# A change to a kernel

A Trainium2 kernel in raw Bass for eight cores. Each change is traced through the code before it is run; then its result is given, and at the end why.

## The inputs

From the reference program:

~~~python
D_MODEL = 1024
BATCH = 4
SEQ = 8192
DEPTH = 1
HEAD_DIM = 64
ATTN_HEADS = 8
KV_HEADS = 2
Q_PER_KV = ATTN_HEADS // KV_HEADS
WINDOW = 128
BLOCK = 128
ATTN_WIDTH = ATTN_HEADS * HEAD_DIM
KV_WIDTH = KV_HEADS * HEAD_DIM
POOL_WINDOWS = (2, 4, 8, 16)
POOL_GROUPS = len(POOL_WINDOWS)
POOL_WIDTH = D_MODEL - ATTN_WIDTH
POOL_GROUP_DIM = POOL_WIDTH // POOL_GROUPS
MIX_WIDTH = ATTN_WIDTH + POOL_WIDTH
IN_WIDTH = ATTN_WIDTH + 2 * KV_WIDTH + POOL_WIDTH
D_FF = ((8 * D_MODEL // 3 + 127) // 128) * 128
N_MOD = 9
ALPHA = (2.0 * DEPTH) ** 0.25
BETA = (8.0 * DEPTH) ** -0.25
LN_EPS = 1e-5
NEG_INF = -1e30
kernel_name = "hybrid_swa_sink_pool_macaron_deepnorm_adaln"
def setup_inputs(seed: int = 0) -> dict:
    key = jax.random.key(seed)
    ks = jax.random.split(key, 24)
    L, D, F = DEPTH, D_MODEL, D_FF
    nrm = lambda k, shape, s: jax.random.normal(k, shape, jnp.float32) * s
    col_scale = jnp.concatenate([
        jnp.ones((ATTN_WIDTH + KV_WIDTH,), jnp.float32),
        jnp.full((KV_WIDTH + POOL_WIDTH,), BETA, jnp.float32)])
    return {
        "x": nrm(ks[0], (BATCH, SEQ, D), 1.0),
        "c": nrm(ks[1], (BATCH, D), 1.0),
        "w_ada": nrm(ks[2], (L, D, N_MOD * D), 0.5 * D ** -0.5),
        "b_ada": nrm(ks[3], (L, N_MOD * D), 0.02),
        "ffn1_w_gate": nrm(ks[4], (L, D, F), D ** -0.5),
        "ffn1_w_up": nrm(ks[5], (L, D, F), BETA * D ** -0.5),
        "ffn1_w_down": nrm(ks[6], (L, F, D), BETA * F ** -0.5),
        "ln1_g": 1.0 + nrm(ks[7], (L, D), 0.02),
        "ln1_b": nrm(ks[8], (L, D), 0.02),
        "w_in": nrm(ks[9], (L, D, IN_WIDTH), D ** -0.5) * col_scale,
        "attn_sinks": nrm(ks[10], (L, ATTN_HEADS), 0.5),
        "pool_w_mix": nrm(ks[11], (L, POOL_GROUPS, POOL_GROUP_DIM, POOL_GROUP_DIM), POOL_GROUP_DIM ** -0.5),
        "pool_scale": 1.0 + nrm(ks[12], (L, POOL_WIDTH), 0.1),
        "w_out": nrm(ks[13], (L, MIX_WIDTH, D), BETA * MIX_WIDTH ** -0.5),
        "ln2_g": 1.0 + nrm(ks[14], (L, D), 0.02),
        "ln2_b": nrm(ks[15], (L, D), 0.02),
        "ffn2_w_gate": nrm(ks[16], (L, D, F), D ** -0.5),
        "ffn2_w_up": nrm(ks[17], (L, D, F), BETA * D ** -0.5),
        "ffn2_w_down": nrm(ks[18], (L, F, D), BETA * F ** -0.5),
        "ln3_g": 1.0 + nrm(ks[19], (L, D), 0.02),
        "ln3_b": nrm(ks[20], (L, D), 0.02),
    }
~~~

## The kernel

This version passes the check below. Parts that the changes do not touch are left out, as marked.

~~~python
import numpy as np
import ml_dtypes
from contextlib import ExitStack
import concourse.bass as bass
import concourse.mybir as mybir
from concourse.bass_utils import run_bass_kernel_spmd
F32 = mybir.dt.float32
BF16 = mybir.dt.bfloat16
ALU = mybir.AluOpType
AF = mybir.ActivationFunctionType
D = 1024
FF = 2816
NFC = 22
SEQ = 8192
NOWN = 32
NBLK = 33
TOK_OWN = 4096
ALPHA = 2.0 ** 0.25
LN_EPS = 1e-5
EPS_POST = LN_EPS / (ALPHA * ALPHA)
POOL_WINDOWS = (2, 4, 8, 16)
PG = 2048
NPAGE = 33
GSC = (0.5 / ALPHA, 1.0 / ALPHA, 0.5 / ALPHA)
TILES0 = [[4 * t + i for i in range(4)] for t in range(6)] + [[24 + 3 * t + i for i in range(3)] for t in range(3)]
TILES1 = [[4 * t + i for i in range(4)] for t in range(8)]
MIX_TILES = [[4 * t + 1 + j for j in range(4)] for t in range(8)]
MODS = range(2, 8)
DOT_FC = (3, 4, 7, 8, 11, 12, 15, 16)
class Tally:
    def __init__(self, nc, es, known):
        self.nc, self.es, self.known = nc, es, known
        self.sem, self.value, self.now = {}, {}, {}
    def named(self, name):
        if name not in self.sem:
            self.sem[name] = self.es.enter_context(self.nc.semaphore("s_" + name))
            self.value[name] = 0
        return self.sem[name]
    def up(self, name, key=None, by=1):
        s = self.named(name)
        self.value[name] += by
        assert (name, key) not in self.now, (name, key)
        self.now[name, key] = self.value[name]
        return s, by
    def at(self, name, key=None):
        s = self.named(name)
        return s, (self.known[name, key] if self.known else 1)
class Banks:
    def __init__(self):
        self.stamp, self.clock, self.taken = [0] * 8, 0, [[] for _ in range(8)]
    def pick(self, n):
        best = None
        for b in range(0, 8, n):
            key = max(self.stamp[b:b + n]) + (4 if n == 1 and self.stamp[b] >= 0 and self.stamp[b ^ 1] >= 0 else 0)
            if min(self.stamp[b:b + n]) >= 0 and (best is None or key < best[0]):
                best = (key, b)
        for i in range(best[1], best[1] + n):
            self.stamp[i] = -1
        return best[1]
    def give(self, b, n, *events):
        self.clock += 1
        for i in range(b, b + n):
            self.stamp[i] = self.clock
            self.taken[i] = list(events)
def gu_page(f, fc):
    return fc if f == 0 else (11 + fc if fc < 8 else 14 + fc if fc < 19 else fc)
def dn_page(f, fc):
    return 22 + fc // 2 if f == 0 else fc // 2
def dn_off(f, fc):
    return (22 * PG if f == 0 else 0) + fc * D
def row_steps(f, t, fc):
    tiles = TILES0 if f == 0 else TILES1
    if t + 1 == len(tiles) or (f == 0 and t == 1):
        return []
    first, step = (10, 3) if (f, t) == (0, 0) else (8, 3) if (f, t) == (1, 0) else (5, 4)
    j, ph = divmod(fc - first, step)
    return [("r%d" % (ph + 1), tiles[t + 1][j])] if fc >= first and ph < 2 and j < len(tiles[t + 1]) else []
# ... lines 78 to 90 left out
def down_steps(f, t, b, h):
    blks = (TILES0 if f == 0 else TILES1)[t]
    if f == 1:
        return ([("p3", blks[b - 1])] if b else []) if h == 0 else [("p1", blks[b]), ("p2", blks[b])]
    if h == 0:
        return [("p3", blks[b - 1]), ("p4", blks[b - 1])] if b else []
    if t == len(TILES0) - 1 and b == len(blks) - 1:
        return [("p5", blks[b - 1]), ("p6", blks[b - 1])]
    return [("p5", blks[b - 1]), ("p1", blks[b]), ("p6", blks[b - 1]), ("p2", blks[b])] if b else [("p1", blks[b]), ("p2", blks[b])]
def seam_steps(n):
    return {0: [("p1", 32), ("p2", 32)], 1: [("p3", 32), ("p4", 32)], 2: [("p5", 32), ("p6", 32)]}.get(n, [])
def row_slot(j):
    return 4 - j % 2
def row_ends(blks):
    return [[b for j, b in enumerate(blks) if j % 2 == i][-1] for i in range(2)]
def stat_slot(f, blk, second):
    if (f, blk) == (0, 32):
        return 6 + second
    k = [b.index(blk) for b in (TILES0 if f == 0 else TILES1) if blk in b][0]
    return 2 * (k % 2) + second
def mix_slot(n):
    return (n + 3) % 5
def e_slot(n):
    return n % 2 + (2 if n < 2 else 0)
def raw_slot(T):
    return min(T, 1) + 2
PLAN = [([("k", 4)], [("q", 0), ("q", 1)]), ([("q", 2), ("q", 3)], []), ([("v", 0)], [("v", 1)]), ([("v", 2)], [("v", 3)])]
CASTS = {n: [("g", (n + 4) % 17)] for n in range(15)}
CASTS.update({20: [("g", 17)], 23: [("g", 2)], 25: [("g", 3)], 24: [("g", 18)], 26: [("g", 21)], 28: [("d", i) for i in range(5)], 30: [("g", 19)],
              31: [("g", 20), ("d", 9), ("d", 10)]})
def build_program():
    known, spot = {}, {}
    build_once(known, spot)
    return build_once(known, spot)
def build_once(known, spot):
    nc = bass.Bass("TRN2", target_bir_lowering=False)
    def din(name, shape, dt=F32):
        return nc.dram_tensor(name, list(shape), dt, kind="ExternalInput").ap()
# ... lines 129 to 133 left out
    wdn_d = [din(f"wdn{f}", [NFC, 128, D]) for f in range(2)]
    lng_d = [din(f"lng{i}", [1, D]) for i in range(3)]
    lnb_d = [din(f"lnb{i}", [1, D]) for i in range(3)]
    w_in_d = din("w_in", [128, 8 * 1280])
    w_out_d = din("w_out", [8, 128, D])
    wmixT_d = din("wmixT", [128, 4 * 128])
    small_d = din("small", [128, 9])
    ident_d = din("ident", [128, 128], BF16)
    masks_d = din("masks", [128, 3 * 128], BF16)
    amat_d = din("amat", [128, 12 * 128], BF16)
    out_c = nc.dram_tensor("out_c", [NOWN, 128, D], F32, kind="ExternalOutput").ap()
    scr_x1 = nc.dram_tensor("scr_x1", [NBLK, 128, D], F32).ap()
    scr_x2 = nc.dram_tensor("scr_x2", [NOWN, 128, D], F32).ap()
    scr_n = [nc.dram_tensor(f"scr_n{i}", [NBLK, 128, D], BF16).ap() for i in range(3)]
    scr_g = [nc.dram_tensor(f"scr_g{i}", [1, D], F32).ap() for i in range(3)]
    with ExitStack() as es:
        tally = Tally(nc, es, known)
        up, at = tally.up, tally.at
        bank = Banks()
        def sb(name, shape, dt=F32):
            return es.enter_context(nc.sbuf_tensor("t_" + name, list(shape), dt))
        W = sb("W", [128, NPAGE * PG], BF16)
# ... lines 156 to 173 left out
        mhalf = sb("mhalf", [128, 1])
        mv = sb("mv", [128, 8, 2])
        rs = sb("rs", [128, 8, 2])
        ps = es.enter_context(nc.psum_tensor("ps", [128, 8, 512], F32))
        aT = aTt[:].rearrange("p (f n) -> p f n", n=512)
        nrow = [nn[:, i * D:(i + 1) * D] for i in range(3)]
        nwide = nn[:, 0:2 * D].bitcast(F32)
        def turned(v):
            return v.rearrange("p (j k n) -> p k j n", j=4, n=32)
        def pair(b):
            return ps[:, b:b + 2, :].rearrange("p a n -> p (a n)")
        def page(p, n=1):
            return W[:, p * PG:(p + n) * PG]
        AO = 5120
        E_v = [v.rearrange("p (j k n) -> p j k n", j=2, k=2)
               for v in [aTt[:, AO + i * 2048:AO + 2048 + i * 2048] for i in range(2)] + [page(17), page(18)]]
        attn_v = [aTt[:, 9216 + i * 512:9728 + i * 512].rearrange("p (c n) -> p c n", n=128) for i in range(2)]
        pool_v = [aTt[:, 10240 + i * 512:10752 + i * 512].rearrange("p (c n) -> p c n", n=128) for i in range(2)]
        vp = W[:, 9 * PG:9 * PG + 6 * 640].rearrange("p (s n) -> p s n", n=640)
        kT = W[:, 19 * PG:19 * PG + 1024].rearrange("p (s n) -> p s n", n=128)
        amat = W[:, 20 * PG:20 * PG + 1536].rearrange("p (s n) -> p s n", n=128)
        masks = W[:, 20 * PG + 1536:20 * PG + 1920].rearrange("p (s n) -> p s n", n=128)
        qT = [page(21).rearrange("p (c n) -> p c n", n=512), nn[:, 0:2 * D].rearrange("p (c n) -> p c n", n=512)]
        win_v = page(0, 5).rearrange("p (k n) -> p k n", n=1280)
        wo_v = page(5, 4).rearrange("p (c n) -> p c n", n=D)
        den = sgt[:].rearrange("p a n -> p (a n)").bitcast(F32)
        x0_v = [aTt[:, 11264 - 2048 * (i + 1):11264 - 2048 * i].bitcast(F32) for i in range(4)]
        n0_v = [nrow[0], nrow[1], nrow[2], aTt[:, 0:D]]
        stage = [page(17 + j).bitcast(F32) for j in range(16)]
        x2_v = [page(p).bitcast(F32) for p in (31, 32)]
        H = [v.rearrange("p (g k n) -> p g k n", k=8, n=32) for v in (hT[:], nrow[2], page(11, 2), page(13, 2))]
        halo = W[:, 19 * PG + 1024:20 * PG].rearrange("p (k n) -> p k n", k=8)
        mixed_v = [v.rearrange("p (k n) -> p k n", k=8) for v in (page(15, 2), page(11, 2), hT[:], aTt[:, 0:4096])]
        def mod_v(T):
            return halo if T < 0 else mixed_v[T if T < 2 else 2 + T % 2]
        gspot = [(lng[:], "lng"), (lnb[:], "lnb"), (gate[:], "gate"), (nwide, "nwide")]
        last0 = len(TILES0) - 1
        def tensor(e):
            def take(n):
                b = bank.pick(n)
                for name, key in bank.taken[b] + (bank.taken[b + 1] if n == 2 and bank.taken[b + 1] != bank.taken[b] else []):
                    e.wait_ge(*at(name, key))
                return b
            def gateup(f, t, fc, T, rows_wait=None):
# ... lines 218 to 228 left out
                else:
                    for gu in range(2):
                        for kc in range(8):
                            o = p * PG + gu * 1024 + kc * 128
                            ins = e.matmul(ps[:, b + gu, 0:T], lhsT=W[:, o:o + 128], rhs=H[0][:, 0:T // 32, kc, :], start=(kc == 0), stop=(kc == 7))
                ins.then_inc(*up("gateup", (f, t, fc)))
                bank.give(b, 2, ("act", (f, t, fc)))
            def down(f, b, h, k, lo, hi):
                for fc in range(lo, hi):
                    o = dn_off(f, fc) + h * 512
                    ins = e.matmul(ps[:, k, :], lhsT=aT[:, fc, b * 128:(b + 1) * 128], rhs=W[:, o:o + 512], start=(fc == 0), stop=(fc == NFC - 1))
                return ins
            def proj_qk(T, c, nb=4):
                b = take(1)
                spot["qk", T, c] = b
                if c == 4 and T < 1:
                    e.wait_ge(*at("w_in"))
                if c == 4:
                    if T > 0:
                        e.wait_ge(*at("h_act", ("mix", T, 7 if T == 1 else 6)))
                        if T > 1:
                            e.wait_ge(*at("h_dve", ("mix", T, 7)))
                    else:
                        e.wait_ge(*(at("h_dve", ("mix", T, 7)) if T < 0 else at("h_act", ("mix", T, 7))))
                n = nb * 128
                for kc in range(8):
                    ins = e.matmul(ps[:, b, 0:n], lhsT=win_v[:, kc, c * 128:(c + 1) * 128], rhs=mod_v(T)[:, kc, :], start=(kc == 0), stop=(kc == 7))
                ins.then_inc(*up("proj", (T, c)))
                bank.give(b, 1, ("qk", (T, c)))
            def proj_v(T, j, blk):
                b = take(2)
                spot["v", blk] = b
                for kc in range(8):
                    for h in range(2):
                        ins = e.matmul(ps[:, b + h, 0:320], lhsT=mod_v(T)[:, kc, j * 128:(j + 1) * 128], rhs=win_v[:, kc, 640 + h * 320:960 + h * 320],
                                       start=(kc == 0), stop=(kc == 7))
                ins.then_inc(*up("values", blk))
                bank.give(b, 2, ("vcopy", blk))
            def scores(n):
# ... lines 268 to 272 left out
                for jj in range(2):
                    sl = (n - 1 + jj) % 8
                    b = take(2)
                    spot["sc", n, jj] = b
                    for kv in range(2):
                        ins = e.matmul(ps[:, b + kv, :].rearrange("p (c q) -> p c q", c=4), lhsT=kT[kv * 64:(kv + 1) * 64, sl, :],
                                       rhs=qT[qb][kv * 64:(kv + 1) * 64, :, (n % 4) * 128:(n % 4 + 1) * 128], start=True, stop=True)
                    ins.then_inc(*up("scores", (n, jj)))
                    bank.give(b, 2, ("exp", (n, jj)))
            def attend(n):
                gb, ie = n + 1, e_slot(n)
                sp_, sc_ = (gb - 1) % 6, gb % 6
                b = take(2)
                spot["at", n] = b
                e.wait_ge(*at("mask", (n, 1)))
                for jj in range(2):
                    for kv in range(2):
                        ins = e.matmul(ps[kv * 64:(kv + 1) * 64, b + 1, :], lhsT=ones[:], rhs=E_v[ie][:, jj, kv, :], start=(jj == 0), stop=(jj == 1))
                ins.then_inc(*up("denom", n))
                e.wait_ge(*at("vcopy", gb))
                for jj, sl in ((0, sp_), (1, sc_)):
                    for kv in range(2):
                        ins = e.matmul(ps[kv * 64:(kv + 1) * 64, b, :], lhsT=vp[:, sl, kv * 64:(kv + 1) * 64], rhs=E_v[ie][:, jj, kv, :],
                                       start=(jj == 0), stop=(jj == 1))
                ins.then_inc(*up("numer", n))
                b2 = take(1)
                spot["pool", n] = b2
                if n == 0:
                    e.wait_ge(*at("mix_ld", "masks"))
                a0 = 8 if n == 0 else 4
                for g in range(4):
                    e.matmul(ps[:, b2, g * 128:(g + 1) * 128], lhsT=vp[:, sp_, 128 + g * 128:256 + g * 128], rhs=amat[:, g, :], start=True, stop=False)
                    ins = e.matmul(ps[:, b2, g * 128:(g + 1) * 128], lhsT=vp[:, sc_, 128 + g * 128:256 + g * 128], rhs=amat[:, a0 + g, :],
                                   start=False, stop=True)
                ins.then_inc(*up("pools", n))
                bank.give(b2, 1, ("pcopy", n))
                bank.give(b, 2, ("attn", n))
            def mix_out(n):
                b = take(2)
                spot["out", n] = b
                e.wait_ge(*at("pcopy", n))
                e.wait_ge(*at("attn", n))
                if n == 0:
                    e.wait_ge(*at("fold", 7))
                for h in range(2):
                    for c in range(8):
                        l = attn_v[n % 2][:, c, :] if c < 4 else pool_v[n % 2][:, c - 4, :]
                        ins = e.matmul(ps[:, b + h, :], lhsT=l, rhs=wo_v[:, c, h * 512:(h + 1) * 512], start=(c == 0), stop=(c == 7))
                ins.then_inc(*up("mixed", n))
                bank.give(b, 2, ("resid", ("mix", n)))
            def fold(c):
                b = take(2)
                spot["fold", c] = b
                if c == 0:
                    e.wait_ge(*at("wmix", 3))
                e.wait_ge(*at(f"xld{c % 3}", ("fold", c)))
                for h in range(2):
                    ins = e.matmul(ps[:, b + h, :], lhsT=xs[3][:, c * 128:(c + 1) * 128], rhs=xs[c % 3][:, h * 512:(h + 1) * 512], start=True, stop=True)
                ins.then_inc(*up("folded", c))
                bank.give(b, 2, ("fold", c))
            def seam(b, h):
                if (b, h) == (0, 0):
                    proj_qk(-1, 4, 1)
                    proj_v(-1, 0, 0)
                    proj_qk(0, 4)
                elif (b, h) == (0, 1):
                    proj_qk(0, 0)
                    proj_qk(0, 1)
                elif (b, h) == (1, 0):
                    proj_qk(0, 2)
                    proj_qk(0, 3)
                    proj_v(0, 0, 1)
                elif (b, h) == (1, 1):
                    scores(0)
                    proj_v(0, 1, 2)
                elif (b, h) == (2, 0):
                    scores(1)
                    proj_v(0, 2, 3)
            e.wait_ge(*at("const", "small"))
            e.wait_ge(*at("rows0", 3))
            for q in range(2):
# ... lines 354 to 356 left out
                for j in range(4):
                    kc = 4 * q + j
                    for i in range(4):
                        ins = e.transpose(out=tv[:, j, i * 128:(i + 1) * 128], in_=n0_v[i][:, kc * 128:(kc + 1) * 128], identity=ident[:])
                ins.then_inc(*up("turned", q))
                bank.give(b, 2, ("h_act", ("ffn", 0, 0, 4 * q + 1)), ("h_dve", ("ffn", 0, 0, 4 * q + 3)))
            for f, tiles in ((0, TILES0), (1, TILES1)):
# ... lines 364 to 431 left out
        def scalar(e):
            def silu(f, t, fc):
                T = len((TILES0 if f == 0 else TILES1)[t]) * 128
                i, b = fc % 2, spot.get(("gu", f, t, fc), 0)
                e.wait_ge(*at("gateup", (f, t, fc)))
                if fc >= 2:
                    e.wait_ge(*at("act", (f, t, fc - 2)))
                elif t:
                    e.wait_ge(*at("act", (f, t - 1, NFC - 2 + fc)))
                e.activation(out=sgt[:, i, 0:T], in_=ps[:, b, 0:T], func=AF.Silu).then_inc(*up("silu", (f, t, fc)))
            def modulate(stage, mi, hb, nb, kcs):
                for kc in kcs:
                    v = H[hb][:, 0:4 * nb, kc, :]
                    e.wait_ge(*at(f"hT{hb}", stage + (3,)))
                    e.activation(out=v, in_=v, func=AF.Identity, scale=msc[:, 3 * mi + 1, kc:kc + 1],
                                 bias=msc[:, 3 * mi, kc:kc + 1]).then_inc(*up("h_act", stage + (kc,)))
            def mix_modulate(T, kcs):
                k = raw_slot(T)
                e.wait_ge(*at(f"hT{k}", ("mix", T, 3)))
                if T == 2:
                    e.wait_ge(*at("gateup", (0, last0, 21)))
                elif T == 3:
                    e.wait_ge(*at("down", (0, last0, 2, 1)))
                elif T > 3:
                    e.wait_ge(*at("values", 4 * T - 4))
                for kc in kcs:
                    e.activation(out=mod_v(T)[:, kc, :].rearrange("p (g n) -> p g n", n=32), in_=H[k][:, :, kc, :], func=AF.Identity,
                                 scale=msc[:, 4, kc:kc + 1], bias=msc[:, 3, kc:kc + 1]).then_inc(*up("h_act", ("mix", T, kc)))
            def store_row(f, blk, k):
                e.wait_ge(*at("flip", ("row", f, blk)))
                e.dma_start(out=scr_n[2 * f][blk], in_=xs[k][:].bitcast(BF16)[:, 0:D]).then_inc(*up(f"rst{k}", (f, blk), 16))
            def sums(i, x, d, tag):
                e.activation(out=d, in_=x, func=AF.Identity, accum_out=ss[:, i, 0:1]).then_inc(*up("s_sum", tag))
                e.wait_ge(*at("s_sum", tag))
                e.activation(out=ss[:, i, 0:1], in_=ss[:, i, 0:1], func=AF.Copy, scale=-1.0 / D).then_inc(*up("s_mean", tag))
                e.wait_ge(*at("s_mean", tag))
                e.activation(out=d, in_=x, func=AF.Square, bias=ss[:, i, 0:1], accum_out=ss[:, i, 1:2]).then_inc(*up("s_sq", tag))
            def normed(i, x, d, tag):
                e.wait_ge(*at("s_root", tag))
                e.activation(out=ss[:, i, 3:4], in_=ss[:, i, 0:1], func=AF.Copy, scale=ss[:, i, 2:3]).then_inc(*up("s_off", tag))
                e.wait_ge(*at("s_off", tag))
                return e.activation(out=d, in_=x, func=AF.Identity, scale=ss[:, i, 2:3], bias=ss[:, i, 3:4])
            def qk(T, c, nb=4):
                b = spot.get(("qk", T, c), 0)
                e.wait_ge(*at("proj", (T, c)))
                if c < 4:
                    if T == 0 and c == 0:
                        e.wait_ge(*at("gateup", (0, last0, 21)))
                    if T == 1 and c == 0:
                        for i in range(2):
                            e.wait_ge(*at(f"nxt{TILES0[last0][i] % 2}", TILES0[last0][i]))
                    e.activation(out=qT[T % 2][:, c, :], in_=ps[:, b, :], func=AF.Copy).then_inc(*up("qk", (T, c)))
                else:
                    s = 7 if T < 0 else 4 * T % 8
                    e.activation(out=kT[:, s:s + nb, :].rearrange("p s n -> p (s n)"), in_=ps[:, b, 0:nb * 128],
                                 func=AF.Copy).then_inc(*up("qk", (T, c)))
            def values(blk):
                b = spot.get(("v", blk), 0)
                e.wait_ge(*at("values", blk))
                e.activation(out=vp[:, blk % 6, :].rearrange("p (a n) -> p a n", n=320), in_=ps[:, b:b + 2, 0:320],
                             func=AF.Copy if blk else AF.Identity, scale=1.0 if blk else small[:, 8:9]).then_inc(*up("vcopy", blk))
            def exps(n):
                for jj in range(2):
                    b = spot.get(("sc", n, jj), 0)
                    e.wait_ge(*at("scores", (n, jj)))
                    if n >= 4:
                        e.wait_ge(*at("numer", n - 2))
                    e.activation(out=E_v[e_slot(n)][:, jj, :, :], in_=ps[:, b:b + 2, :], func=AF.Exp, scale=0.125).then_inc(*up("exp", (n, jj)))
            def attend(n):
                b2 = spot.get(("pool", n), 0)
                e.wait_ge(*at("pools", n))
                if n >= 2:
                    e.wait_ge(*at("mixed", n - 2))
                e.activation(out=pool_v[n % 2].rearrange("p c q -> p (c q)"), in_=ps[:, b2, :], func=AF.Copy).then_inc(*up("pcopy", n))
                e.wait_ge(*at("den", n))
                e.activation(out=den, in_=den, func=AF.Ln).then_inc(*up("logden", n))
                e.wait_ge(*at("logden", n))
                e.activation(out=den, in_=den, func=AF.Exp, scale=-1.0).then_inc(*up("recip", n))
            def mix_scale(n):
                k, s = mix_slot(n), n % 4
                e.wait_ge(*at("centre", ("mix", n)))
                e.wait_ge(*at("root", ("mix", n)))
                e.activation(out=xs[k][:], in_=xs[k][:], func=AF.Copy, scale=rs[:, s, 1:2]).then_inc(*up("scaled", n))
            def seam(b, h):
                if (b, h) == (0, 0):
                    qk(-1, 4, 1)
                    values(0)
                    qk(0, 4)
                elif (b, h) == (0, 1):
                    qk(0, 0)
                    qk(0, 1)
                elif (b, h) == (1, 0):
                    qk(0, 2)
                    qk(0, 3)
                    values(1)
                    mix_modulate(1, range(4))
                elif (b, h) == (1, 1):
                    exps(0)
                    values(2)
                    mix_modulate(1, range(4, 8))
                elif (b, h) == (2, 0):
# ... lines 533 to 536 left out
            e.wait_ge(*at("c_ld"))
            e.activation(out=crow[:], in_=crow[:], func=AF.Silu).then_inc(*up("c_silu"))
            for i in range(4):
                e.wait_ge(*at(f"x0_{i}", "first"))
                sums(i, x0_v[i], n0_v[i], ("first", i))
            for i in range(4):
                normed(i, x0_v[i], n0_v[i], ("first", i)).then_inc(*up("rows0", i))
            e.wait_ge(*at("const", "small"))
            e.activation(out=small[:, 0:4], in_=small[:, 0:4], func=AF.Exp).then_inc(*up("sinkexp"))
            e.wait_ge(*at("modrow", 0))
            e.wait_ge(*at("modrow", 1))
# ... lines 548 to 627 left out
        def vector(e):
            def act(f, t, fc):
                T = len((TILES0 if f == 0 else TILES1)[t]) * 128
                b = spot.get(("gu", f, t, fc), 0)
                e.wait_ge(*at("silu", (f, t, fc)))
                if (f, t) == (0, 1) and fc in (6, 10, 14, 18):
                    e.wait_ge(*at(f"tst{(fc - 6) // 4}"))
                e.tensor_tensor(out=aT[:, fc, 0:T], in0=ps[:, b + 1, 0:T], in1=sgt[:, fc % 2, 0:T], op=ALU.mult).then_inc(*up("act", (f, t, fc)))
            def sums(x, s, tag):
                for h in range(2):
                    ins = e.bn_stats(out=stt[:, s, h, :], in_=x[:, h * 512:(h + 1) * 512])
                ins.then_inc(*up("sums", tag))
            def meanvar(s, eps, tag):
                e.wait_ge(*at("sums", tag))
                e.bn_aggr(out=mv[:, s, :], in_=stt[:, s, :, :].rearrange("p a s -> p (a s)")).then_inc(*up("mean", tag))
                e.wait_ge(*at("mean", tag))
                e.tensor_scalar_add(out=rs[:, s, 0:1], in0=mv[:, s, 1:2], scalar1=eps).then_inc(*up("var", tag))
            def centre(x, s, g, tag):
                e.wait_ge(*at("mean", tag))
                e.scalar_tensor_tensor(out=x, in0=x, scalar=mv[:, s, 0:1], in1=g, op0=ALU.subtract, op1=ALU.mult).then_inc(*up("centre", tag))
            def normalise(x, s, tag):
                if spare:
                    e.wait_ge(*at("flip", spare[-1]))
                e.tensor_scalar(out=nrow[2], in0=x, scalar1=mv[:, s, 0:1], scalar2=rs[:, s, 1:2], op0=ALU.subtract,
                                op1=ALU.mult).then_inc(*up("norm", tag))
            def flip(d, tag):
                e.wait_ge(*(at("norm_s", tag[1]) if tag[0] == "third" else at("norm", tag)))
                e.transpose(out=turned(d), in_=nrow[2].rearrange("p (k j n) -> p k j n", j=4, n=32)).then_inc(*up("flip", tag))
                spare.append(tag)
            spare = []
            def dot(v, j):
                r, kk = divmod(j, 8)
                e.scalar_tensor_tensor(out=v, in0=v, scalar=1.0, in1=crow[:], op0=ALU.mult, op1=ALU.mult,
                                       accum_out=msc[:, r, kk:kk + 1]).then_inc(*up("dot", j))
# ... lines 662 to 677 left out
            def step(f, t, kind, blk):
                if kind in ("r1", "r2"):
                    j = (TILES0 if f == 0 else TILES1)[t + 1].index(blk)
                    k, s, tag = row_slot(j), 4 + j, ("row", f, blk)
                    if kind == "r1":
                        e.wait_ge(*at(f"xld{k}", tag))
                        sums(xs[k][:], s, tag)
                        meanvar(s, LN_EPS, tag)
                    else:
                        e.wait_ge(*at("root", tag))
                        if (f, t, j) == (0, 0, 0):
                            e.wait_ge(*at("turned", 1))
                        normalise(xs[k][:], s, tag)
                        flip(xs[k][:].bitcast(BF16)[:, 0:D], tag)
                    return
                if kind == "held":
                    return
                tiles = TILES0 if f == 0 else TILES1
                k = [b.index(blk) for b in tiles if blk in b][0]
                x = xs[k][:]
                s, tag = stat_slot(f, blk, kind > "p3"), ("post" if kind < "p4" else "next", f, blk)
                if kind == "p1":
                    e.wait_ge(*(at("held", blk) if f == 0 and blk < 4 else at("resid", (f, blk))))
                    sums(x, s, tag)
                elif kind == "p2":
                    meanvar(s, EPS_POST, tag)
                    if blk == 0:
                        e.wait_ge(*at("lng", 0 if f == 0 else 2))
                    centre(x, s, lng[:], tag)
                elif kind == "p3":
                    e.wait_ge(*at("root", tag))
                    e.wait_ge(*at("centre", tag))
                    if blk == 0:
                        e.wait_ge(*at("lnb", 0 if f == 0 else 2))
                    e.scalar_tensor_tensor(out=x, in0=x, scalar=rs[:, s, 1:2], in1=lnb[:], op0=ALU.mult, op1=ALU.add).then_inc(*up("post", (f, blk)))
                elif kind == "p4":
                    e.wait_ge(*at("post", (f, blk)))
                    sums(x, s, tag)
                elif kind == "p5":
                    meanvar(s, LN_EPS, tag)
                else:
                    e.wait_ge(*at("root", tag))
                    if blk == TILES0[last0][0]:
                        e.wait_ge(*at("h_dve", ("mix", -1, 7)))
                    normalise(x, s, tag)
                    if blk == 32:
                        e.wait_ge(*at("xst2", ("x1", 32)))
                        flip(x.bitcast(BF16)[:, 0:D], tag)
                    else:
                        if blk >= 2:
                            e.wait_ge(*at(f"nxt{blk % 2}", blk - 2))
                        flip(nrow[blk % 2], tag)
            def modulate(stage, mi, hb, nb, kcs):
                for kc in kcs:
                    v = H[hb][:, 0:4 * nb, kc, :]
                    e.wait_ge(*at(f"hT{hb}", stage + (3,)))
                    e.tensor_scalar(out=v, in0=v, scalar1=msc[:, 3 * mi + 1, kc:kc + 1], scalar2=msc[:, 3 * mi, kc:kc + 1], op0=ALU.mult,
                                    op1=ALU.add).then_inc(*up("h_dve", stage + (kc,)))
            def mix_modulate(T, kcs):
                k = raw_slot(T)
# ... lines 738 to 746 left out
                for kc in kcs:
                    e.tensor_scalar(out=mod_v(T)[:, kc, :].rearrange("p (g n) -> p g n", n=32), in0=H[k][:, :, kc, :], scalar1=msc[:, 4, kc:kc + 1],
                                    scalar2=msc[:, 3, kc:kc + 1], op0=ALU.mult, op1=ALU.add).then_inc(*up("h_dve", ("mix", T, kc)))
            def mask(n):
                for jj in range(2):
                    if n == 0 and jj == 0:
                        e.wait_ge(*at("mix_ld", "masks"))
                    mi = 0 if jj else (2 if n == 0 else 1)
                    v = E_v[e_slot(n)][:, jj, :, :].rearrange("p k (c q) -> p (k c) q", q=128)
                    e.wait_ge(*at("exp", (n, jj)))
                    e.tensor_tensor(out=v, in0=v, in1=masks[:, mi, :].unsqueeze(1).to_broadcast([128, 8, 128]), op=ALU.mult).then_inc(*up("mask", (n, jj)))
            def denom(n):
                b = spot.get(("at", n), 0)
                e.wait_ge(*at("denom", n))
                if n == 0:
                    e.wait_ge(*at("sinkexp"))
                e.tensor_tensor(out=den.rearrange("p (c q) -> p c q", c=4), in0=ps[:, b + 1, :].rearrange("p (c q) -> p c q", c=4),
                                in1=small[:, 0:4].unsqueeze(2).to_broadcast([128, 4, 128]), op=ALU.add).then_inc(*up("den", n))
            def attn(n):
                b = spot.get(("at", n), 0)
                e.wait_ge(*at("numer", n))
                e.wait_ge(*at("recip", n))
                if n >= 2:
                    e.wait_ge(*at("mixed", n - 2))
                e.tensor_tensor(out=attn_v[n % 2].rearrange("p c q -> p (c q)"), in0=ps[:, b, :], in1=den, op=ALU.mult).then_inc(*up("attn", n))
            def mix_sums(n):
                e.wait_ge(*at("resid", ("mix", n)))
                sums(xs[mix_slot(n)][:], n % 4, ("mix", n))
                meanvar(n % 4, EPS_POST, ("mix", n))
            def mix_centre(n):
                if n == 0:
                    e.wait_ge(*at("c_ln"))
                centre(xs[mix_slot(n)][:], n % 4, crow[:], ("mix", n))
            def mix_resid(n):
                k, b = mix_slot(n), spot.get(("out", n), 0)
                e.wait_ge(*at("mixed", n))
                e.wait_ge(*at(f"xld{k}", ("mix", n)))
                e.tensor_tensor(out=xs[k][:], in0=pair(b), in1=xs[k][:], op=ALU.add).then_inc(*up("resid", ("mix", n)))
            def seam(b, h):
                if (b, h) == (1, 1):
                    mask(0)
                elif (b, h) == (2, 0):
                    mask(1)
# ... lines 790 to 800 left out
            for q in range(2):
# ... lines 802 to 804 left out
                for j in range(2, 4):
                    kc = 4 * q + j
                    e.tensor_scalar(out=H[0][:, :, kc, :], in0=tv[:, j, :].rearrange("p (g n) -> p g n", n=32), scalar1=msc[:, 1, kc:kc + 1], scalar2=msc[:, 0, kc:kc + 1], op0=ALU.mult,
                                    op1=ALU.add).then_inc(*up("h_dve", ("ffn", 0, 0, kc)))
            for f, tiles in ((0, TILES0), (1, TILES1)):
                for t, blks in enumerate(tiles):
# ... lines 811 to 849 left out
                    for b in range(len(blks)):
                        k = spot.get(("dn", f, t, b), 0)
                        for h in range(2):
# ... lines 853 to 857 left out
                            if h == 1:
                                e.wait_ge(*at(f"xld{b}", ("res", f, blks[b])))
                                e.wait_ge(*at("gated", (f, t, b, 1)))
                                e.tensor_tensor(out=xs[b][:], in0=pair(k), in1=xs[b][:], op=ALU.add).then_inc(*up("resid", (f, blks[b])))
                            if f == 0 and t == last0:
                                seam(b, h)
                            for kind, blk in down_steps(f, t, b, h):
                                step(f, t, kind, blk)
                if f == 1:
                    step(1, 7, "p3", 31)
                    break
                denom(0)
                attn(0)
                for n in range(NOWN):
                    t, i = divmod(n, 4)
                    if n:
                        mix_sums(n - 1)
                    if n + 2 < NOWN:
                        mask(n + 2)
                    if t == 7:
                        act(1, 0, 2 * i)
                    if n + 1 < NOWN:
                        if t == 7:
                            e.wait_ge(*at("act", (1, 0, 2 * i)))
                        denom(n + 1)
                    if n:
                        mix_centre(n - 1)
                    if n + 1 < NOWN:
                        attn(n + 1)
                    if t == 7:
                        act(1, 0, 2 * i + 1)
                    mix_resid(n)
                    for kind, blk in seam_steps(n):
                        step(0, last0, kind, blk)
                    if 8 <= n < 24:
                        j, ph = divmod(n - 8, 4)
                        if ph == 2:
                            e.wait_ge(*at(f"x2ld{j % 2}", j))
# ... lines 896 to 907 left out
        def gpsimd(e):
            def cast_gu(f, fc):
                p = gu_page(f, fc)
                e.dma_start(out=page(p), in_=wgu_d[f][fc]).then_inc(*up(f"page{p}", f, 16))
            def cast_dn(f, i):
                p = dn_page(f, 2 * i)
                e.dma_start(out=page(p).rearrange("p (c n) -> p c n", n=D),
                            in_=wdn_d[f][2 * i:2 * i + 2].rearrange("c p n -> p c n")).then_inc(*up(f"page{p}", f, 16))
            def root(s, tag):
                e.wait_ge(*at("var", tag))
                e.tensor_tensor(out=rs[:, s, 1:2], in0=rs[:, s, 0:1], in1=mhalf[:], op=ALU.pow).then_inc(*up("root", tag))
            def first_root(i, tag):
                e.wait_ge(*at("s_sq", tag))
                e.tensor_scalar(out=ss[:, i, 1:2], in0=ss[:, i, 1:2], scalar1=1.0 / D, scalar2=LN_EPS, op0=ALU.mult,
                                op1=ALU.add).then_inc(*up("s_var", tag))
                e.wait_ge(*at("s_var", tag))
                e.tensor_tensor(out=ss[:, i, 2:3], in0=ss[:, i, 1:2], in1=mhalf[:], op=ALU.pow).then_inc(*up("s_root", tag))
            def step(f, t, kind, blk):
                if kind == "r1":
                    root(4 + (TILES0 if f == 0 else TILES1)[t + 1].index(blk), ("row", f, blk))
                if kind == "held":
                    if blk == 0:
                        e.wait_ge(*at("gate", "gate0"))
                    e.wait_ge(*at("raw", blk))
                    e.tensor_tensor(out=xs[blk][:], in0=xs[blk][:], in1=gate[:], op=ALU.mult).then_inc(*up("held_g", blk))
                    e.wait_ge(*(at("xld4", ("held", blk)) if blk else at("nwide", "x")))
                    e.wait_ge(*at("held_g", blk))
                    e.tensor_tensor(out=xs[blk][:], in0=xs[blk][:], in1=xs[4][:] if blk else nwide, op=ALU.add).then_inc(*up("held", blk))
                if kind[0] != "p":
                    return
                k = [b.index(blk) for b in (TILES0 if f == 0 else TILES1) if blk in b][0]
                if kind == "p2":
                    root(stat_slot(f, blk, 0), ("post", f, blk))
                elif kind == "p3":
                    e.wait_ge(*at("post", (f, blk)))
                    e.dma_start(out=scr_x1[blk] if f == 0 else out_c[blk], in_=xs[k][:]).then_inc(*up(f"xst{k}", ("x1" if f == 0 else "out", blk), 16))
                elif kind == "p5":
                    root(stat_slot(f, blk, 1), ("next", f, blk))
                elif kind == "p6":
                    e.wait_ge(*at("flip", ("next", f, blk)))
                    e.dma_start(out=scr_n[1][blk], in_=xs[2][:].bitcast(BF16)[:, 0:D] if blk == 32 else nrow[blk % 2]).then_inc(*up(
                        "nxt_last" if blk == 32 else f"nxt{blk % 2}", blk, 16))
            def mix_finish(n):
                k = mix_slot(n)
                e.wait_ge(*at("scaled", n))
                if n == 0:
                    e.wait_ge(*at("gate", "lnb1"))
                e.tensor_tensor(out=xs[k][:], in0=xs[k][:], in1=gate[:], op=ALU.add).then_inc(*up("shifted", n))
                e.wait_ge(*at("shifted", n))
                e.dma_start(out=scr_x2[n], in_=xs[k][:]).then_inc(*up(f"xst{k}", ("x2", n), 16))
            def cast_mix(n):
                for kind, i in CASTS.get(n, ()):
                    if kind == "d":
                        if i == 0:
                            e.wait_ge(*at("values", 32))
                        if i == 9:
                            e.wait_ge(*at("pools", 31))
                        cast_dn(1, i)
                        continue
# ... lines 967 to 973 left out
                    elif i in (6, 7):
                        e.wait_ge(*at("numer", i - 6))
                    elif i == 8:
                        e.wait_ge(*at("down", (0, last0, 2, 1)))
                    elif i in (17, 18):
                        e.wait_ge(*at(f"r2st{i - 17}", i - 15))
                    elif i == 19:
                        e.wait_ge(*at("scores", (31, 1)))
                    elif i == 20:
                        e.wait_ge(*at("pools", 31))
                        e.wait_ge(*at("mask", (31, 1)))
                    elif i == 21:
                        e.wait_ge(*at("scores", (27, 1)))
                    cast_gu(1, i)
            e.wait_ge(*at("consts"))
            for i in range(4):
                first_root(i, ("first", i))
            e.wait_ge(*at("ada12"))
            for fc in range(NFC):
# ... lines 993 to 1038 left out
            def load_h(stage, a, blks, hb):
                n = len(blks)
                s = scr_n[a][blks[0]:blks[0] + n].rearrange("b (i a) c -> a (b i) c", i=4)
                for j in range(4):
                    e.dma_start(out=H[hb][32 * j:32 * j + 32, 0:4 * n].rearrange("p g k n -> p g (k n)"),
                                in_=s[:, :, 256 * j:256 * j + 256]).then_inc(*up(f"hT{hb}", stage + (j,), 16))
            def row_load(f, t, j):
                blk = (TILES0 if f == 0 else TILES1)[t + 1][j]
                k = row_slot(j)
                e.dma_start(out=xs[k][:], in_=x_c[blk] if f == 0 else scr_x2[blk]).then_inc(*up(f"xld{k}", ("row", f, blk), 16))
            def left(f, blk):
                k = [b.index(blk) for b in (TILES0 if f == 0 else TILES1) if blk in b][0]
                e.wait_ge(*at(f"xst{k}", ("x1" if f == 0 else "out", blk)))
                if blk == 32:
                    e.wait_ge(*at("nxt_last", 32))
                elif f == 0:
                    e.wait_ge(*at("norm", ("next", 0, blk)))
            def res_load(f, b, blk):
                e.dma_start(out=xs[b][:], in_=x_c[blk] if f == 0 else scr_x2[blk]).then_inc(*up(f"xld{b}", ("res", f, blk), 16))
            def ada_load(t, j):
                a = 8 * (t + 1) + j
                e.dma_start(out=xs[j % 3][:], in_=adaT[a]).then_inc(*up(f"xld{j % 3}", ("ada", a), 16))
            def gate_out(i):
                to = scr_g[i].rearrange("o (k q j) -> (o k) q j", q=4, j=32)
                e.wait_ge(*at("gturned", i))
                for q in range(4):
                    e.dma_start(out=to[:, q, :], in_=gsT[32 * q:32 * q + 8, :]).then_inc(*up("scg", (i, q), 16))
# ... lines 1066 to 1181 left out
            def mix_load(n):
                k = mix_slot(n)
                if n >= 5:
                    e.wait_ge(*at(f"xst{k}", ("x2", n - 5)))
                elif n >= 2:
                    left(0, TILES0[last0][n - 2])
                else:
                    e.wait_ge(*at("fold", 3 if n == 0 else 7))
                e.dma_start(out=xs[k][:], in_=scr_x1[n + 1]).then_inc(*up(f"xld{k}", ("mix", n), 16))
# ... lines 1191 to 1261 left out
_NC_CACHE = {}
# ... lines 1263 to 1267 left out
    gen = np.zeros((2, 4, 128, 128), np.float32)
    first = np.zeros((4, 128, 128), np.float32)
# ... lines 1270 to 1282 left out
def kernel(x, c, w_ada, b_ada, ffn1_w_gate, ffn1_w_up, ffn1_w_down, ln1_g, ln1_b,
# ... lines 1284 to 1290 left out
    bf = ml_dtypes.bfloat16
    cur, prev, gen, first = _consts()
    def gu(wg, wu):
        a = np.stack([f32(wg[0]), f32(wu[0])]).reshape(2, 8, 128, NFC, 128)
        return np.ascontiguousarray(a.transpose(3, 2, 0, 1, 4)).reshape(NFC, 128, PG)
# ... lines 1296 to 1319 left out
    for core in range(8):
        b, half = core // 2, core % 2
        own = x[b, half * TOK_OWN:(half + 1) * TOK_OWN]
        halo = x[b, TOK_OWN - 128:TOK_OWN] if half == 1 else x[b, 0:128]
        m = dict(shared)
        m["x_c"] = np.concatenate([halo, own], axis=0).reshape(NBLK, 128, D)
        m["c_row"] = c[b:b + 1]
        sm = small.copy()
        sm[:, 8] = float(half)
        m["small"] = sm
        m["masks"] = np.concatenate([cur, prev, prev * half], axis=1).astype(bf)
        am = np.concatenate([gen[0], gen[1], gen[1] if half else first], axis=0)
        m["amat"] = np.ascontiguousarray(am.transpose(1, 0, 2)).reshape(128, 12 * 128).astype(bf)
        in_maps.append(m)
    res = run_bass_kernel_spmd(nc, in_maps, core_ids=list(range(8)))
    out = np.empty((4, SEQ, D), np.float32)
    for core in range(8):
        b, half = core // 2, core % 2
        out[b, half * TOK_OWN:(half + 1) * TOK_OWN] = np.asarray(res.results[core]["out_c"], dtype=np.float32).reshape(TOK_OWN, D)
    return out
~~~

## The check

Each version is built for the chip and then run in the instruction-level simulator with its race detector on. The run must end, and the outputs must be finite and agree with the reference within bounds. A version can fail by a data race, a semaphore race, a deadlock, NaN or inf, wrong values, a read of memory that it has not written, or a refusal by the build. The simulator fills memory that was never written with NaN and refuses most reads of bytes that still belong to an earlier tile.

## Change 1, to the kernel above

~~~diff
--- before.py
+++ after.py
@@ -140,7 +140,7 @@
     small_d = din("small", [128, 9])
     ident_d = din("ident", [128, 128], BF16)
     masks_d = din("masks", [128, 3 * 128], BF16)
-    amat_d = din("amat", [128, 12 * 128], BF16)
+    amat_d = din("amat", [128, 8 * 144], BF16)
     out_c = nc.dram_tensor("out_c", [NOWN, 128, D], F32, kind="ExternalOutput").ap()
     scr_x1 = nc.dram_tensor("scr_x1", [NBLK, 128, D], F32).ap()
     scr_x2 = nc.dram_tensor("scr_x2", [NOWN, 128, D], F32).ap()
@@ -180,6 +180,8 @@
         nwide = nn[:, 0:2 * D].bitcast(F32)
         def turned(v):
             return v.rearrange("p (j k n) -> p k j n", j=4, n=32)
+        def pooled(b):
+            return ps[:, b:b + 2, 0:288].rearrange("p a (c q) -> p a c q", c=2)
         def pair(b):
             return ps[:, b:b + 2, :].rearrange("p a n -> p (a n)")
         def page(p, n=1):
@@ -191,7 +193,8 @@
         pool_v = [aTt[:, 10240 + i * 512:10752 + i * 512].rearrange("p (c n) -> p c n", n=128) for i in range(2)]
         vp = W[:, 9 * PG:9 * PG + 6 * 640].rearrange("p (s n) -> p s n", n=640)
         kT = W[:, 19 * PG:19 * PG + 1024].rearrange("p (s n) -> p s n", n=128)
-        amat = W[:, 20 * PG:20 * PG + 1536].rearrange("p (s n) -> p s n", n=128)
+        amat = W[:, 20 * PG:20 * PG + 1152].rearrange("p (s n) -> p s n", n=144)
+        tail_v = [W[:, 20 * PG + 1152 + i * 128:20 * PG + 1280 + i * 128].bitcast(F32) for i in range(2)]
         masks = W[:, 20 * PG + 1536:20 * PG + 1920].rearrange("p (s n) -> p s n", n=128)
         qT = [page(21).rearrange("p (c n) -> p c n", n=512), nn[:, 0:2 * D].rearrange("p (c n) -> p c n", n=512)]
         win_v = page(0, 5).rearrange("p (k n) -> p k n", n=1280)
@@ -279,6 +282,18 @@
                                        rhs=qT[qb][kv * 64:(kv + 1) * 64, :, (n % 4) * 128:(n % 4 + 1) * 128], start=True, stop=True)
                     ins.then_inc(*up("scores", (n, jj)))
                     bank.give(b, 2, ("exp", (n, jj)))
+            def pools(n):
+                b2 = take(2)
+                spot["pool", n] = b2
+                if n < 0:
+                    e.wait_ge(*at("mix_ld", "masks"))
+                    e.wait_ge(*at("vcopy", 0))
+                for g in range(4):
+                    lo = 128 if n < 0 else 0
+                    ins = e.matmul(ps[:, b2 + g // 2, g % 2 * 144 + lo:g % 2 * 144 + 144], lhsT=vp[:, (n + 1) % 6, 128 + g * 128:256 + g * 128],
+                                   rhs=amat[:, g + (4 if n == 0 else 0), lo:144], start=True, stop=True)
+                ins.then_inc(*up("pools", n))
+                bank.give(b2, 2, ("ptail", n), ("tcopy", n)) if n >= 0 else bank.give(b2, 2, ("tcopy", n))
             def attend(n):
                 gb, ie = n + 1, e_slot(n)
                 sp_, sc_ = (gb - 1) % 6, gb % 6
@@ -295,22 +310,13 @@
                         ins = e.matmul(ps[kv * 64:(kv + 1) * 64, b, :], lhsT=vp[:, sl, kv * 64:(kv + 1) * 64], rhs=E_v[ie][:, jj, kv, :],
                                        start=(jj == 0), stop=(jj == 1))
                 ins.then_inc(*up("numer", n))
-                b2 = take(1)
-                spot["pool", n] = b2
-                if n == 0:
-                    e.wait_ge(*at("mix_ld", "masks"))
-                a0 = 8 if n == 0 else 4
-                for g in range(4):
-                    e.matmul(ps[:, b2, g * 128:(g + 1) * 128], lhsT=vp[:, sp_, 128 + g * 128:256 + g * 128], rhs=amat[:, g, :], start=True, stop=False)
-                    ins = e.matmul(ps[:, b2, g * 128:(g + 1) * 128], lhsT=vp[:, sc_, 128 + g * 128:256 + g * 128], rhs=amat[:, a0 + g, :],
-                                   start=False, stop=True)
-                ins.then_inc(*up("pools", n))
-                bank.give(b2, 1, ("pcopy", n))
+                pools(n)
                 bank.give(b, 2, ("attn", n))
             def mix_out(n):
                 b = take(2)
                 spot["out", n] = b
                 e.wait_ge(*at("pcopy", n))
+                e.wait_ge(*at("ptail", n))
                 e.wait_ge(*at("attn", n))
                 if n == 0:
                     e.wait_ge(*at("fold", 7))
@@ -338,6 +344,7 @@
                 elif (b, h) == (0, 1):
                     proj_qk(0, 0)
                     proj_qk(0, 1)
+                    pools(-1)
                 elif (b, h) == (1, 0):
                     proj_qk(0, 2)
                     proj_qk(0, 3)
@@ -497,12 +504,21 @@
                     if n >= 4:
                         e.wait_ge(*at("numer", n - 2))
                     e.activation(out=E_v[e_slot(n)][:, jj, :, :], in_=ps[:, b:b + 2, :], func=AF.Exp, scale=0.125).then_inc(*up("exp", (n, jj)))
+            def tails(n):
+                b2 = spot.get(("pool", n), 0)
+                e.wait_ge(*at("pools", n))
+                if n >= 1:
+                    e.wait_ge(*at("ptail", n - 1))
+                e.activation(out=tail_v[n % 2].rearrange("p (a c q) -> p a c q", a=2, c=2), in_=pooled(b2)[:, :, :, 128:144],
+                             func=AF.Copy).then_inc(*up("tcopy", n))
             def attend(n):
                 b2 = spot.get(("pool", n), 0)
                 e.wait_ge(*at("pools", n))
                 if n >= 2:
                     e.wait_ge(*at("mixed", n - 2))
-                e.activation(out=pool_v[n % 2].rearrange("p c q -> p (c q)"), in_=ps[:, b2, :], func=AF.Copy).then_inc(*up("pcopy", n))
+                e.activation(out=pool_v[n % 2].rearrange("p (a c) q -> p a c q", a=2)[:, :, :, 16:128], in_=pooled(b2)[:, :, :, 16:128],
+                             func=AF.Copy).then_inc(*up("pcopy", n))
+                tails(n)
                 e.wait_ge(*at("den", n))
                 e.activation(out=den, in_=den, func=AF.Ln).then_inc(*up("logden", n))
                 e.wait_ge(*at("logden", n))
@@ -520,6 +536,7 @@
                 elif (b, h) == (0, 1):
                     qk(0, 0)
                     qk(0, 1)
+                    tails(-1)
                 elif (b, h) == (1, 0):
                     qk(0, 2)
                     qk(0, 3)
@@ -769,6 +786,14 @@
                 if n >= 2:
                     e.wait_ge(*at("mixed", n - 2))
                 e.tensor_tensor(out=attn_v[n % 2].rearrange("p c q -> p (c q)"), in0=ps[:, b, :], in1=den, op=ALU.mult).then_inc(*up("attn", n))
+            def ptail(n):
+                b2 = spot.get(("pool", n), 0)
+                e.wait_ge(*at("pools", n))
+                e.wait_ge(*at("tcopy", n - 1))
+                if n >= 2:
+                    e.wait_ge(*at("mixed", n - 2))
+                e.tensor_tensor(out=pool_v[n % 2].rearrange("p (a c) q -> p a c q", a=2)[:, :, :, 0:16], in0=pooled(b2)[:, :, :, 0:16],
+                                in1=tail_v[(n - 1) % 2].rearrange("p (a c q) -> p a c q", a=2, c=2), op=ALU.add).then_inc(*up("ptail", n))
             def mix_sums(n):
                 e.wait_ge(*at("resid", ("mix", n)))
                 sums(xs[mix_slot(n)][:], n % 4, ("mix", n))
@@ -867,6 +892,7 @@
                     step(1, 7, "p3", 31)
                     break
                 denom(0)
+                ptail(0)
                 attn(0)
                 for n in range(NOWN):
                     t, i = divmod(n, 4)
@@ -883,6 +909,7 @@
                     if n:
                         mix_centre(n - 1)
                     if n + 1 < NOWN:
+                        ptail(n + 1)
                         attn(n + 1)
                     if t == 7:
                         act(1, 0, 2 * i + 1)
@@ -1328,8 +1355,9 @@
         sm[:, 8] = float(half)
         m["small"] = sm
         m["masks"] = np.concatenate([cur, prev, prev * half], axis=1).astype(bf)
-        am = np.concatenate([gen[0], gen[1], gen[1] if half else first], axis=0)
-        m["amat"] = np.ascontiguousarray(am.transpose(1, 0, 2)).reshape(128, 12 * 128).astype(bf)
+        after = gen[0][:, :, 0:16]
+        am = np.concatenate([np.concatenate([gen[1], after], axis=2), np.concatenate([gen[1] if half else first, after], axis=2)], axis=0)
+        m["amat"] = np.ascontiguousarray(am.transpose(1, 0, 2)).reshape(128, 8 * 144).astype(bf)
         in_maps.append(m)
     res = run_bass_kernel_spmd(nc, in_maps, core_ids=list(range(8)))
     out = np.empty((4, SEQ, D), np.float32)
~~~

### Trace

1. The diff in order.
- `amat_d` shrinks from `12 * 128` to `8 * 144` columns.
- `pooled(b)` is a new view of columns 0:288 of two adjacent PSUM banks.
- `amat` becomes 8 slots of 144 in page 20. `tail_v` is two fp32 buffers in the page 20 columns this frees.
- PE gains `pools(n)`, which takes two banks. `attend` calls it in place of the one-bank accumulating block. `mix_out` also waits on `ptail`. The PE seam (0,1) gains `pools(-1)`.
- ACT gains `tails(n)` (semaphore `tcopy`). `pcopy` is narrowed to columns 16:128. The ACT seam (0,1) gains `tails(-1)`.
- DVE gains `ptail(n)`, called before each `attn`.
- The host packs `gen[1]` or `first` with 16 columns of `gen[0]`.

2. Sizes. `amat` is 8*144 = 1152 bf16 columns. `tail_v[0]` covers 1152..1280 and `tail_v[1]` covers 1280..1408; masks start at 1536, so nothing overlaps. 128 bf16 bitcast to fp32 gives 64 = 2*2*16, which matches the rearrange. Each bank holds 2*144 = 288 fp32, below 512. `g=3` writes bank b2+1 at 144..288. Every operand has at most four dims and is a PSUM or SBUF operand on ACT, DVE or PE. The line that loads `amat_d` is not printed; its form is left open.

3. Values. Does the split sum equal the old one? The old result was vp[prev]·gen[0] + vp[cur]·gen[1].
- `pools(n)` uses slot `(n + 1) % 6`. Columns 0:128 give the current part, and 128:144 give what this block adds to the next one's first 16 queries.
- For n=-1 the slot is 0 (the halo) and `lo` is 128, so columns 128:144 and 272:288 are written. `tails(-1)` reads exactly those.
- For n=0 the matrix index is g+4, the `first` variant for half 0. Its tail is the same `after`.
- For n=31 the slot is 32%6 = 2.
- A pooling window of at most 16 reaches back 15 rows, so 16 columns suffice by the window sizes; `_consts` is partly left out.

`start=True` on g=1 clears bits in the bank that g=0 wrote, but the Trainium skill (PSUM) says only bits are cleared, not data. Each group is a single matmul, so nothing is lost.

4. Does each read have a writer? `pools(-1)` waits on `mix_ld` masks and `vcopy` 0; `values(0)` runs on ACT in seam (0,0), earlier. `pools(n)` for n>=0 follows `e.wait_ge(*at("vcopy", gb))` in `attend`, which covers slot n+1. `tail_v[1]` is written by `tcopy(-1)` before `ptail(0)`, which waits on `tcopy`, -1. Closed.

5. Reuse of `tail_v`. `tails(1)` overwrites slot 1, which `ptail(0)` reads; it waits on `ptail`, 0. `tails(2)` overwrites slot 0, read by `ptail(1)`, and waits on `ptail`, 1. The middle trip n=16 writes slot 0, read by `ptail(15)`, and waits on it. The line `e.wait_ge(*at("ptail", n - 1))` closes this.

6. Can the new waits form a cycle? ACT `tails(n)` needs `ptail(n-1)`, which DVE issues just after `denom(n-1)`. `ptail(n-1)` needs `pools(n-1)`, `tcopy(n-2)` and `mixed(n-3)`, all earlier. DVE's `attn(n-1)` comes after `ptail(n-1)` and needs `recip(n-1)`, which ACT issues after `tails(n-1)`; that needs `ptail(n-2)`. Every edge points backwards in n. The earlier `mix_ld` wait on PE in seam (0,1) depends on a load whose issue place is left out; no cycle can be formed from the printed lines.

7. `pool_v` writes. `pcopy` writes columns 16:128 and `ptail` 0:16 of each group, so they are disjoint. `mix_out` waits for both. The reuse after n-2 is held by `mixed` on both engines. Closed.

8. Bank release. `bank.give(b2, 2, ("ptail", n), ("tcopy", n))` omits `pcopy`. `pcopy(n)` is issued before `tcopy(n)` on ACT, whose queue the Trainium skill (PSUM) calls strict FIFO. In addition `mix_out(n)` waits on `pcopy(n)` directly. This is a lesser point than the next one.

9. Who reads the pair b2, and when? On ACT, `attend(n)` waits on `pools`, n and `mixed`, n-2, then `pcopy` reads `pooled(b2)[:, :, :, 16:128]` and `tails` reads `[:, :, :, 128:144]`. On DVE, `ptail(n)` waits on `pools`, n, `tcopy`, n-1 and `mixed`, n-2, then reads `pooled(b2)[:, :, :, 0:16]`. Both engines touch banks b2 and b2+1 on all 128 partitions.

Is either ordered behind the other? For n=0, ACT needs `pools(0)`; DVE needs `pools(0)` and `tcopy(-1)`. `tcopy(-1)` comes long before. DVE reaches `ptail(0)` after `denom(0)`, whose `denom` semaphore precedes `pools` on PE, so both engines can be released by the same increment of `pools`. `pcopy(0)` carries no wait on `ptail(0)`, and `ptail(0)` carries none on `pcopy(0)` or `tcopy(0)`.

Disjoint columns do not help. The Trainium skill (PSUM) states that two engines on one bank and quadrant at the same time raise `PSUM_COLLISION`, a ScalarE read with a VectorE read included, also on disjoint columns. Before the change only `pcopy` read the pool bank, so this sharing is new. In the printed code elsewhere DVE and ACT take different banks of a pair: `silu` reads b, `act` reads b+1. The conflict is open at every n from 0 to 31.

10. End of page 20's use. `cast_mix`, for i == 20, waits on `pools`, 31 and `mask`, (31, 1), then `cast_gu(1, 20)` fills `gu_page(1, 20)` = 20. That was enough while page 20 held only `amat` and masks. Now `ptail(31)` reads `tail_v[0]` and `tails(31)` writes `tail_v[1]` in that page, both after `pools(31)`. Neither `ptail`, 31 nor `tcopy`, 31 is waited for. Could an earlier wait on the gpsimd queue cover it? The call site of `cast_mix` in gpsimd is left out. The printed waits alone leave a DMA write into page 20 against an ACT write and a DVE read.

11. Weighing. Values, sizes, first writers and slot reuse close. The unordered ACT and DVE reads of the same two PSUM banks are met first, at n=0, and recur for every block, since one `pools` increment frees both engines. The page 20 cast at n=31 is a second unordered access on the printed waits, with its queue position unseen. The forecast is a race report for the shared bank pair at the first `ptail`, with the page 20 overlap behind it.

Verdict before the run: it fails with a data race (chance of passing: 9 in 100).

### Result

The version failed with a data race.

~~~text
PsumBankConflict: PSUM bank conflict (core 0): DVE READ(ps) and the earlier Activation READ(ps) both use PSUM bank 4, partitions 0-31, and nothing orders them: the earlier instruction is Activation instruction #377 and engine DVE is only synchronized with Activation instructions through #374.
Prior Instruction I-12810 : ACT Activation out=[dt.float32@t_W_set+21056:[[33792, 128], [1, 64]]] in=[dt.float32@ps_set+2176:[[4096, 128], [512, 2], [144, 2], [1, 16]], 0, 1, 0] func=ActivationFunctionType.Copy  update:S[s_tcopy]++1
Current Instruction I-16222 : DVE TensorTensor out=[dt.bfloat16@t_aT_set+10240:[[11264, 128], [128, 4], [1, 16]]] in=[dt.float32@ps_set+2048:[[4096, 128], [512, 2], [144, 2], [1, 16]], dt.float32@t_W_set+21120:[[33792, 128], [1, 64]]] op=AluOpType.add  update:S[s_ptail]++1
~~~

## Trying a fix

Step 9 found it: the message's tcopy read of bank 4 (21056, tail_v[0]) and ptail read (21120, tail_v[1]) are both n=0. ptail(n) must wait for tcopy(n), behind pcopy(n). Step 10's cast into page 20 likely needs ptail(31) too.

~~~diff
--- before.py
+++ after.py
@@ -790,5 +790,5 @@
                 b2 = spot.get(("pool", n), 0)
                 e.wait_ge(*at("pools", n))
-                e.wait_ge(*at("tcopy", n - 1))
+                e.wait_ge(*at("tcopy", n))
                 if n >= 2:
                     e.wait_ge(*at("mixed", n - 2))
@@ -1010,4 +1010,5 @@
                         e.wait_ge(*at("pools", 31))
                         e.wait_ge(*at("mask", (31, 1)))
+                        e.wait_ge(*at("ptail", 31))
                     elif i == 21:
                         e.wait_ge(*at("scores", (27, 1)))
~~~

The count of tcopy(n) covers pcopy(n), tcopy(n) and tcopy(n-1). No cycle is added on DVE: tcopy(n) needs only ptail(n-1), and attn(n), next on DVE, already waits for the later recip(n). The page 20 cast now follows both tail users. The risk is the left-out place of cast_mix(31) and the bank rotation, where pools takes two banks while attend holds two; neither has run past n=0. Chance of passing: 82 in 100.

The patched version passed the check.

The run confirms that both patched waits together build, end and pass; the patched version was not run on a chip. Waiting for `tcopy(n)` cures the fault and gives up the overlap of the two engines' reads. The page 20 wait was never tested alone and rests on the unseen place of `cast_mix`.

"are both n=0" is unproven: an even n is shown. "neither has run past n=0" is unproven for the same reason. 21056 is where `tcopy` writes. "needs only ptail(n-1)" omits `pools(n)` and, from n=2, `mixed(n-2)`.

## Why change 1 failed

The rule comes from the Trainium skill (PSUM) and the message alike: two engines in one bank and quadrant need an order, even for two reads of disjoint columns. Before the change `pcopy` was the sole reader of the pool bank, and its release waited on `pcopy`. A run on the chip is harmed when the two reads overlap: the skill measured PSUM_COLLISION and wrong data for ScalarE-read with VectorE-read.

The trace in hindsight. The forecast of the trace was right. Step 9 decided it, by finding no wait between the two readers at equal n. Step 11's reading that n=0 is met first is likely, but no n is printed.

Step 6 has two false phrases. The first is `ptail(n-1)` "which DVE issues just after `denom(n-1)`". That holds for `ptail(0)` and `ptail(1)`; from `ptail(2)` on, `mix_centre` stands between. The second is "Every edge points backwards in n": `ptail(n-1)` needs `pools(n-1)` and `attn(n-1)` needs `recip(n-1)`, both at equal n, where the issue order within one n keeps them acyclic. The conclusion that no cycle forms is unaffected.

Step 10 leaves a second overlap open on the printed waits, which no run shown reports. The patched version closes it: its cast also waits on `ptail`, 31, which now follows `tcopy`, 31. Step 10 rested on the left-out call site of `cast_mix`, and steps 2, 3 and 6 each left a hidden part open. The passing run settles the doubts of steps 2, 3 and 6 for the simulator only. It does not settle whether the cast raced before, because the patch changes that wait.

To carry over. When a change gives a second engine an access, read or write, to a PSUM bank and quadrant that another engine uses, check that a wait orders the two accesses, because one producer semaphore can release both and disjoint columns do not separate them.
